# Gated block of relative-bias, forgetting and memory attention heads with output projection

A Trainium2 kernel in raw Bass, and a series of changes to it. Each change is traced through the code, then its result is given.

Each engine runs its own stream inside one `nc.Block()`, and counted semaphores order the streams. Weights arrive in the four-slot ring `raw`; the scalar engine rounds each unit into `whi`, the vector engine forms the remainder `wlo`, and the tensor engine adds three products per tile into the `acc` banks and raises `unit_used`. A body has 32 such units. The first body runs `beside_first` on the scalar, vector and tensor engines, which prepares norms, gains and the bias tiles kept in `bias_dram`, while `pool` computes the inverse square roots. Later bodies interleave an attention group through the `side` banks and views of `group`, and the merge and output loops follow.

## The inputs

The reference program's inputs, by name, type and shape:

~~~text
x: float32 [1, 256, 2048]
mem: float32 [1, 256, 2048]
norm_g: float32 [1, 2048]
mem_norm_g: float32 [1, 2048]
w_in: float32 [1, 2048, 18440]
b_forget: float32 [1, 8]
b_gate: float32 [1, 3, 2048]
rel_bias: float32 [32, 12]
q_norm_a: float32 [1, 128]
k_norm_a: float32 [1, 128]
q_norm_b: float32 [1, 128]
k_norm_b: float32 [1, 128]
q_norm_m: float32 [1, 256]
k_norm_m: float32 [1, 256]
w_mem_kv: float32 [1, 2048, 2048]
w_proj_a: float32 [1, 1536, 2048]
w_proj_b: float32 [1, 1024, 2048]
w_proj_m: float32 [1, 1024, 2048]
w_out: float32 [1, 2048, 2048]
~~~

## The kernel

This version passes the check below. Parts that the changes do not touch are left out, as marked.

~~~python
import math
import numpy as np
import concourse.bass as bass
from concourse import mybir
from concourse.alu_op_type import AluOpType as ALU
F32 = mybir.dt.float32
F32R = mybir.dt.float32r
ACT = mybir.ActivationFunctionType
AX = mybir.AxisListType
P = 128
D = 2048
S = 256
TT = S // P
KT = D // P
CW = 512
A_HEADS, B_HEADS, M_HEADS, HD, MD = 12, 8, 4, 128, 256
AW, BW, MW = A_HEADS * HD, B_HEADS * HD, M_HEADS * MD
A0 = 0
B0 = 4 * AW
F0 = B0 + 4 * BW
M0 = F0 + B_HEADS
G0 = M0 + 2 * MW
NCOLS = G0 + 3 * D
EPS = 1e-6
MASKED = 1e30
LK = 4
UK = 2
RING = 4
CU = KT // UK
BODY_U = 4 * CU
PROJ_K = (MW // P, AW // P, BW // P)
MERGE_U = 3 * CU + sum(PROJ_K) // UK
M_GROUPS = MW // CW
A_GROUPS = AW // CW
B_GROUPS = BW // CW
AB_GROUPS = A_GROUPS + B_GROUPS
GROUPS = M_GROUPS + AB_GROUPS
NCH = D // CW
OZ_M, OZ_A, OZ_B = 0, PROJ_K[0], PROJ_K[0] + PROJ_K[1]
SEG = 3 * P
S_SCORES = (0, 1)
S_PROBT = (9, 10)
S_PV = 14
S_QT, S_KT = 15, 23
S_OZT = 20
U_Z = (2, 3)
U_LOGITS = (3, 5)
U_PROBS = (4, 6)
U_COPY = (12, 13)
U_OZ = (17, 18)
U_SQ = (10, 18)
U_NORM = (13, 21)
U_EVAC = (18, 26)
U_SPLIT = (23, 24)
U_V = (27, 28)
def last_use(slot, n):
    return max(x for x in range(n) if x % RING == slot)
def x_evac(s):
    return {0: (0,), 1: (1, 2), 2: (3, 4), 3: (5, 6), 4: (7,)}.get(s, ())
def hybrid_block(nc, x, mem, norm_g, mem_norm_g, w_in, b_forget, b_gate, rel_bias,
                 q_norm_a, k_norm_a, q_norm_b, k_norm_b, q_norm_m, k_norm_m,
                 w_mem_kv, w_proj_a, w_proj_b, w_proj_m, w_out, consts, onehot, out):
    def sb(name, shape, dt=F32):
        return nc.alloc_sbuf_tensor(name, shape, dt)
# ... lines 65 to 70 left out
    group = sb("group", [P, 8 * 1024])
    def part(at, n):
        return group[:, at:at + n]
    qT = part(0, 1024).rearrange("p (b s) -> p b s", b=4)
    kT = part(1024, 1024).rearrange("p (b s) -> p b s", b=4)
    v_sb = part(2048, 1024).rearrange("p (t c) -> p t c", t=TT)
    silz = part(3072, 1024).rearrange("p (t c) -> p t c", t=TT)
    qn = part(4096, 1024).rearrange("p (t c) -> p t c", t=TT)
    probs = part(5120, 4 * SEG).rearrange("p (h c) -> p h c", h=4)
    probs_m = part(5120, 1024).rearrange("p (h t c) -> p h t c", h=2, t=TT)
    bias = part(5120 + 4 * SEG, 4 * SEG).rearrange("p (h c) -> p h c", h=4)
    mem_sb = part(0, 2 * D).rearrange("p (t c) -> p t c", t=TT)
    waste = part(3 * D, D)
    fbT = part(5120, S)[0:B_HEADS]
    gates = [part(1024 * i, 1024).rearrange("p (t c) -> p t c", t=TT) for i in range(3)]
    merged, product = silz, qn
    gate_b = part(5120 + 4 * SEG, 3 * CW).rearrange("p (i c) -> p i c", i=3)
    res = [part(0, 1024), part(1024, 1024), part(5120, 1024), part(5120 + 4 * SEG, 1024)]
    res = [r.rearrange("p (t c) -> p t c", t=TT) for r in res]
    cst = sb("cst", [P, P + S + S])
    ident = cst[:, 0:P]
    tri = cst[:, P:P + S]
    causal = cst[:, P + S:P + 2 * S]
    oh = sb("oh", [33, SEG])
    rel = sb("rel", [33, A_HEADS])
    dvec = oh[0:A_HEADS, :]
# ... lines 97 to 108 left out
    ssx = sb("ssx", [P, 4])
    msx = sb("msx", [P, 4])
    rsx = sb("rsx", [P, 4])
    hrx = sb("hrx", [P, TT])
    ss = sb("ss", [P, 8])
    ms = sb("ms", [P, 8])
    rs = sb("rs", [P, 8])
    rmin = sb("rmin", [P, 8])
    den = sb("den", [P, 8])
    inv = sb("inv", [P, 8])
    spare = sb("spare", [P, 2])
    rden = sb("rden", [P, 8])
    rel_dram = nc.dram_tensor("rel_by_distance", (A_HEADS, SEG), F32, kind="Internal").ap()
    bias_dram = nc.dram_tensor("bias_tiles", (AB_GROUPS, P, 4, SEG), F32, kind="Internal").ap()
    acc = [[nc.alloc_psum_tensor(f"acc{c}{t}", [P, CW], F32) for t in range(TT)] for c in range(2)]
    side = [nc.alloc_psum_tensor(f"side{i}", [P, CW], F32) for i in range(4)]
    x_banks = side + acc[1] + side[0:2]
    sem = nc.alloc_semaphore
    load_in = [sem(f"load_in{i}") for i in range(RING)]
    x_in = [sem(f"x_in{i}") for i in range(TT)]
    gx_in, mem_in = sem("gx_in"), sem("mem_in")
    ident_in, cst_in = sem("ident_in"), sem("cst_in")
    small_in, wf_in = sem("small_in"), sem("wf_in")
    hi_done, lo_done, unit_used = sem("hi_done"), sem("lo_done"), sem("unit_used")
# ... lines 133 to 138 left out
    qkT_done, qkT_evac = sem("qkT_done"), sem("qkT_evac")
    z_tanh, gains_set = sem("z_tanh"), sem("gains_set")
    bias_in, bias_out = sem("bias_in"), sem("bias_out")
    gb_in, gate_tanh = sem("gb_in"), sem("gate_tanh")
    mixed, mergedT_done, m_hi, m_lo = sem("mixed"), sem("mergedT_done"), sem("m_hi"), sem("m_lo")
    res_in, out_sem = sem("res_in"), sem("out_sem")
    pre = {n: sem("pre_" + n) for n in (
        "half rel gains sumx meanx rootx halfx xT x_hi x_lo wf_hi wf_lo dvec dvec_sb dvec_out "
        "summ meanm rootm mTp mT_hi mT_lo "
        "fbT fbT_sb fb v0 v1 vneg e u ln c1 c2 c3 c4 lf wtri ccol ccol_sb crow fbias").split()}
    def at(n, k):
        return n + k
    x_v = x.rearrange("b (t p) d -> (b t) p d", p=P)
    mem_v = mem.rearrange("b (t p) d -> (b t) p d", p=P)
    out_v = out.rearrange("b (t p) d -> (b p) t d", p=P)
    x_c = x.rearrange("b (t p) d -> (b p) t d", p=P)
    w_in_v = w_in.rearrange("l (p k) n -> (l p) k n", k=KT)
    w_kv_v = w_mem_kv.rearrange("l (p k) n -> (l p) k n", k=KT)
    w_pa = w_proj_a.rearrange("l (k p) n -> (l p) k n", p=P)
# ... lines 158 to 160 left out
    def body_chunks(kind, b):
        if kind == "m":
            return [(w_in_v[:, :, M0:], b * CW), (w_kv_v, b * CW), (w_kv_v[:, :, MW:], b * CW),
                    (w_in_v[:, :, M0 + MW:], b * CW)]
        if kind == "a":
            return [(w_in_v[:, :, A0 + i * AW:], b * CW) for i in range(4)]
        return [(w_in_v[:, :, B0 + i * BW - A_GROUPS * CW:], b * CW) for i in range(4)]
    block = nc.Block()
    with block as block:
        @block.sync
        def _(sp):
# ... lines 172 to 174 left out
            def load(view, col, k, slot):
                sp.dma_start(raw[:, slot], view[:, k:k + LK, bass.ds(col, CW)]).then_inc(load_in[slot], 16)
            def loads(chunks, u0, before):
                i = 0
                for view, col, tiles in chunks:
                    for k in range(0, tiles, LK):
# ... lines 181 to 191 left out
                        if before is None and i == 3:
                            sp.dma_start(cst[:, P:], consts[:, P:]).then_inc(cst_in, 16)
                        i += 1
            def body(kind, b, u0, before):
                loads([(w, c, KT) for w, c in body_chunks(kind, b)], u0, before)
# ... lines 197 to 204 left out
            def merge(n, first, u0, before):
                c = (n - first) * CW
                views = [(w_in_v[:, :, G0 + i * D:], KT) for i in (2, 0, 1)]
                views += [(w_pm, PROJ_K[0]), (w_pa, PROJ_K[1]), (w_pb, PROJ_K[2])]
                loads([(w[:, :, first * CW:], c, tiles) for w, tiles in views], u0, before)
# ... lines 210 to 213 left out
            loads([(w_o, n * CW, KT) for n in range(NCH)], m0 + NCH * MERGE_U, MERGE_U // 2)
        @block.gpsimd
        def _(pool):
            pool.memset(half[:], -0.5).then_inc(pre["half"], 1)
            pool.wait_ge(pre["half"], 1)
            pool.memset(rel[32:33, :], 1.0).then_inc(pre["rel"], 1)
            pool.wait_ge(pre["rel"], 1)
            pool.wait_ge(pre["meanx"], 1)
            pool.tensor_tensor(rsx[:, 0:2], msx[:, 0:2], half[:, 0:2], ALU.pow).then_inc(pre["rootx"], 1)
            for i in range(2 * M_GROUPS):
                pool.wait_ge(means, i + 1)
                pool.tensor_tensor(rs[:, 0:4], ms[:, 0:4], half[:, 0:4], ALU.pow).then_inc(roots, 1)
                if i == 0:
                    pool.wait_ge(pre["meanm"], 1)
                    pool.wait_ge(pre["rootx"], 1)
                    pool.tensor_tensor(rsx[:, 2:4], msx[:, 2:4], half[:, 0:2], ALU.pow).then_inc(pre["rootm"], 1)
            with pool.Fori(2 * M_GROUPS, 2 * GROUPS) as i:
                pool.wait_ge(means, i + 1)
                pool.tensor_tensor(rs[:], ms[:], half[:], ALU.pow).then_inc(roots, 1)
        @block.scalar
        def _(act):
            def hi(u0, s, lc, before=BODY_U):
                ld = s // 2
                slot = ld % RING
                act.wait_ge(load_in[slot], at(16 * lc[slot], 16 * (ld // RING + 1)))
                if s >= RING:
                    act.wait_ge(unit_used, at(u0, s - RING + 1))
                elif not (isinstance(u0, int) and u0 == 0):
                    act.wait_ge(unit_used, at(u0, last_use(s, before) - before + 1))
                act.activation(whi[:, s % RING], raw[:, slot, UK * (s % 2):UK * (s % 2) + UK], ACT.Copy)\
                   .then_inc(hi_done, 1)
# ... lines 245 to 253 left out
            act.dma_start(oh[:], onehot).then_inc(small_in, 16)
            act.dma_start(bf[:], b_forget.to_broadcast([P, B_HEADS])).then_inc(small_in, 16)
            act.wait_ge(gx_in, 32)
            act.activation(spare[:, 0:1], gx[:, 0:1], ACT.Tanh)
            def tokens_hi(j):
                act.wait_ge(pre["xT"], j + 1)
                for i in range(2):
                    k = 2 * j + i
                    o = act.activation(hT[0][:, k], x_banks[j][:, i * S:(i + 1) * S], ACT.Copy, scale=gx[:, k:k + 1])
                o.then_inc(pre["x_hi"], 1)
            def beside_first(s):
                if s in (12, 13):
                    t = s - 12
                    if t:
                        act.wait_ge(pre["summ"], t)
                    act.activation(waste, mem_sb[:, t], ACT.Square, accum_out=ssx[:, 2 + t:3 + t])\
                       .then_inc(pre["summ"], 1)
                if s == 1:
                    with nc.allow_non_contiguous_dma(reason="eight columns, once"):
                        act.dma_start(wf[:], w_in_v[:, :, F0:F0 + B_HEADS]).then_inc(wf_in, 16)
                for r in range(2):
                    for j in range(4):
# ... lines 276 to 285 left out
                if s == 17:
                    act.wait_ge(pre["vneg"], 1)
                    act.activation(ls[3][:], ls[2][:], ACT.Exp).then_inc(pre["e"], 1)
                if s == 15:
                    act.wait_ge(pre["dvec"], 1)
                    act.activation(dvec, side[2][0:A_HEADS, 0:SEG], ACT.Copy).then_inc(pre["dvec_sb"], 1)
                    act.wait_ge(pre["dvec_sb"], 1)
                    act.dma_start(rel_dram, dvec).then_inc(pre["dvec_out"], 16)
                if s == 19:
                    act.wait_ge(pre["u"], 1)
                    act.activation(ls[5][:], ls[4][:], ACT.Ln).then_inc(pre["ln"], 1)
                if s == 18:
                    act.wait_ge(pre["dvec_out"], 16)
                    for g in range(A_GROUPS):
                        for c0, n, d0 in ((0, 2 * P, 0), (P, P, 2 * P)):
                            src = bass.AP(rel_dram.tensor, g * 4 * SEG + P - 1 + c0, [[SEG, 4], [-1, P], [1, n]])
                            act.dma_start(bias_dram[g, :, :, d0:d0 + n].rearrange("p h c -> h p c"), src)\
                               .then_inc(bias_out, 16)
                if s in (27, 31):
                    i = (27, 31).index(s)
                    act.wait_ge(pre["fbias"], i + 1)
                    act.dma_start(bias_dram[A_GROUPS + i], bias).then_inc(bias_out, 16)
            def square(kind, w, c, norm, t):
                act.wait_ge(unit_used, CU * c + CU)
                if isinstance(norm, int) and norm == 1:
                    act.wait_ge(pre["rootm"], 1)
                if isinstance(norm, int) and norm == 0:
                    act.wait_ge(pre["rootx"], 1)
                else:
                    act.wait_ge(qkT_done, at(2 * norm, 0))
                r = t + (TT if kind == "m" and w else 0)
                act.activation(qn[:, t], acc[w][t][:], ACT.Square, scale=rsx[:, r:r + 1]).then_inc(squares, 1)
            def z_post(g, t):
                act.wait_ge(unit_used, BODY_U * g + BODY_U)
                if isinstance(g, int) and g == 0:
                    act.wait_ge(pre["halfx"], 1)
                else:
                    act.wait_ge(ozT_done, at(2 * g, 0))
                act.activation(silz[:, t], acc[1][t][:], ACT.Tanh, scale=hrx[:, t:t + 1]).then_inc(z_tanh, 1)
            def evac(kind, norm, which, bank, g):
# ... lines 326 to 333 left out
                if kind == "m":
                    for i in range(2):
                        o = act.activation(dst[:, 2 * bank + i], ps[:, i * S:(i + 1) * S], ACT.Copy,
                                           scale=(gq, gk)[which][:, AB_GROUPS + i:AB_GROUPS + i + 1])
                else:
                    act.wait_ge(gains_set, at(g, 1 - M_GROUPS))
                    o = act.activation(dst[:, 2 * bank:2 * bank + 2], ps[:], ACT.Copy,
                                       scale=gcur[:, which:which + 1])
                o.then_inc(qkT_evac, 1)
            def exps(kind, a, step):
                act.wait_ge(logits_done, at(2 * a, step + 1))
                if kind == "m":
                    if a > 0:
                        act.wait_ge(pv_done, 2 * a)
                    for t in range(TT):
                        i = 2 * step + t
                        o = act.activation(probs_m[:, step, t], side[step][:, t * S:(t + 1) * S], ACT.Exp,
                                           bias=rmin[:, i:i + 1], scale=-1.0, accum_out=den[:, i:i + 1])
                else:
                    for h in (2 * step, 2 * step + 1):
                        for i, c0, n in ((2 * h, 0, 2 * P), (2 * h + 1, 2 * P, P)):
                            o = act.activation(probs[:, h, c0:c0 + n], probs[:, h, c0:c0 + n], ACT.Exp,
                                               bias=rmin[:, i:i + 1], scale=-1.0, accum_out=den[:, i:i + 1])
                o.then_inc(probs_done, 1)
            def split_oz(k0, a, bank):
                act.wait_ge(ozT_done, at(2 * a, bank + 1))
                act.wait_ge(pre["fb"], 1)
                act.activation(ozT[0][:, bass.ds(k0 + 2 * bank, 2)], side[bank][:], ACT.Copy).then_inc(oz_hi, 1)
            def attention(kind, a, k0, s):
                if s in U_PROBS:
                    exps(kind, a, U_PROBS.index(s))
                if s in U_SPLIT:
                    split_oz(k0, a, U_SPLIT.index(s))
            def body(kind, g, b, lc, attn):
                u0 = g * BODY_U
                for s in range(BODY_U):
                    if attn is None:
                        for j in x_evac(s):
                            tokens_hi(j)
                    hi(u0, s, lc)
                    if attn is None:
                        beside_first(s)
                    else:
                        if s in U_Z:
                            z_post(attn[1], U_Z.index(s))
                        attention(*attn, s)
                    for w in range(2):
                        for t in range(TT):
                            if s == U_SQ[w] + t:
                                square(kind, w, 4 * g + w, 2 * g + w, t)
                            if s == U_EVAC[w] + t:
                                evac(kind, 2 * g + w, w, t, g)
                    if attn is not None and kind == "ab" and s == 11:
                        if not (isinstance(b, int) and b == 0):
                            act.wait_ge(logits_done, at(2 * g, 0))
                            act.dma_start(bias, bias_dram[bass.ds(b, 1)].rearrange("g p h c -> (g p) h c"))\
                               .then_inc(bias_in, 16)
                        else:
                            act.wait_ge(bias_out, 16 * (2 * A_GROUPS + B_GROUPS))
                            act.dma_start(bias, bias_dram[0]).then_inc(bias_in, 16)
            per = 2 * CU // RING
            body("m", 0, 0, [0] * 4, None)
# ... lines 396 to 403 left out
            def merged_split(n, bank):
                act.wait_ge(mergedT_done, at(2 * n, bank + 1))
                act.wait_ge(unit_used, M_GROUPS * BODY_U)
                act.activation(mT[0][:, bass.ds(4 * n + 2 * bank, 2)], side[bank][:], ACT.Copy).then_inc(m_hi, 1)
            def merge(n, attn):
                lc = [base[s] + n * merge_l[s] for s in range(RING)]
                for s in range(MERGE_U):
# ... lines 411 to 417 left out
                    if s == 7:
# ... lines 419 to 423 left out
                        else:
                            act.wait_ge(chunk_taken, 2 * (4 * GROUPS + 6 * n))
                            for i, src in enumerate((2, 0, 1)):
                                act.dma_start(gate_b[:, i], b_gate[0, src:src + 1, bass.ds(n * CW, CW)]
                                              .to_broadcast([P, CW])).then_inc(gb_in, 16)
                    for i in range(3):
                        for t in range(TT):
# ... lines 431 to 455 left out
        def _(dve):
            def lo(u0, s):
                dve.wait_ge(hi_done, at(u0, s + 1))
                dve.tensor_tensor(wlo[:, s % RING], raw[:, (s // 2) % RING, UK * (s % 2):UK * (s % 2) + UK],
                                  whi[:, s % RING].bitcast(F32), ALU.subtract).then_inc(lo_done, 1)
            def chain(name, n, ins):
                ins.then_inc(pre[name], 1)
                dve.wait_ge(pre[name], n)
            for t in range(TT):
# ... lines 465 to 468 left out
                dve.tensor_tensor_reduce(out=waste, in0=xr, in1=xr, scale=1.0, scalar=0.0, op0=ALU.mult,
                                         op1=ALU.add, accum_out=ssx[:, t:t + 1]).then_inc(pre["sumx"], 1)
            dve.wait_ge(gx_in, 32)
            def tokens_lo(j):
                dve.wait_ge(pre["x_hi"], j + 1)
                for i in range(2):
                    k = 2 * j + i
                    o = dve.scalar_tensor_tensor(hT[1][:, k], x_banks[j][:, i * S:(i + 1) * S], gx[:, k:k + 1],
                                                 hT[0][:, k].bitcast(F32), ALU.mult, ALU.subtract)
                o.then_inc(pre["x_lo"], 1)
            def norm_sums(g, norm, kind):
                heads, dim = (4, HD) if kind == "ab" else (2, MD)
                dve.wait_ge(squares, at(2 * norm, 2))
                dve.reduce_sum(ss[:, 0:2 * heads], qn.rearrange("p t (h d) -> p (t h) d", d=dim), AX.X)\
                   .then_inc(sums, 1)
                dve.wait_ge(sums, at(norm, 1))
                dve.tensor_scalar(ms[:, 0:2 * heads], ss[:, 0:2 * heads], 1.0 / dim, EPS, ALU.mult, ALU.add)\
                   .then_inc(means, 1)
            def normalise(kind, norm, w, t):
                heads, dim = (4, HD) if kind == "ab" else (2, MD)
                dve.wait_ge(roots, at(norm, 1))
                if isinstance(norm, int) and norm == 1:
                    dve.wait_ge(pre["rootm"], 1)
                r = rs[:, t * heads:(t + 1) * heads].rearrange("p (h o) -> p h o", o=1).to_broadcast([P, heads, dim])
                x = t + (TT if kind == "m" and w else 0)
                dve.scalar_tensor_tensor(qn[:, t].rearrange("p (h d) -> p h d", d=dim),
                                         acc[w][t][:].rearrange("p (h d) -> p h d", d=dim), rsx[:, x:x + 1], r,
                                         ALU.mult, ALU.mult).then_inc(chunk_taken, 1)
            def silu(g, t):
                dve.wait_ge(z_tanh, at(2 * g, t + 1))
                dve.scalar_tensor_tensor(silz[:, t], silz[:, t], 1.0, acc[1][t][:], ALU.add, ALU.mult)\
                   .then_inc(chunk_taken, 1)
            def logits(kind, a, step):
                dve.wait_ge(scores_done, at(2 * a, step + 1))
                if kind == "m":
                    dve.tensor_reduce(rmin[:, 2 * step:2 * step + 2], side[step][:].rearrange("p (t c) -> p t c", t=TT),
                                      AX.X, ALU.min).then_inc(logits_done, 1)
                    return
                dve.wait_ge(bias_in, at(16 * (a - M_GROUPS), 16))
                dve.wait_ge(pv_done, at(2 * a, 0))
                dve.wait_ge(pre["crow"], 2)
                dve.memset(spare[:, step:step + 1], 0.0)
                for h in (2 * step, 2 * step + 1):
                    for i, c0, n in ((2 * h, 0, 2 * P), (2 * h + 1, 2 * P, P)):
                        o = dve.tensor_tensor_reduce(out=probs[:, h, c0:c0 + n], in0=side[h][:, c0:c0 + n],
                                                     in1=bias[:, h, c0:c0 + n], scale=1.0, scalar=3e38,
                                                     op0=ALU.add, op1=ALU.min, accum_out=rmin[:, i:i + 1])
                o.then_inc(logits_done, 1)
            def copy_probT(kind, a, step):
                dve.wait_ge(probT_done, at(2 * a, step + 1))
                if kind == "m":
                    o = dve.tensor_copy(probs_m[:, step].rearrange("p t c -> p (t c)"), side[step][:])
                else:
                    for h in (2 * step, 2 * step + 1):
                        o = dve.tensor_copy(probs[:, h], side[h][:, 0:SEG])
                o.then_inc(probT_copied, 1)
            def half_inverse(kind, a):
                n = 8 if kind == "ab" else 4
                dve.wait_ge(probs_done, at(2 * a, 2))
                dve.reciprocal(inv[:, 0:n], den[:, 0:n]).then_inc(inv_done, 1)
                dve.wait_ge(inv_done, at(a, 1))
                for t in range(TT):
                    first = t if kind == "m" else 1 - t
                    o = dve.tensor_scalar(rden[:, first:n:2], inv[:, first:n:2], hrx[:, t:t + 1], None, ALU.mult)
                o.then_inc(rden_done, 1)
# ... lines 534 to 550 left out
            def split_oz(k0, a, bank):
                dve.wait_ge(oz_hi, at(2 * a, bank + 1))
                dve.tensor_tensor(ozT[1][:, bass.ds(k0 + 2 * bank, 2)], side[bank][:].rearrange("p (k s) -> p k s", k=2),
                                  ozT[0][:, bass.ds(k0 + 2 * bank, 2)].bitcast(F32), ALU.subtract).then_inc(oz_lo, 1)
            def attention(kind, a, k0, s):
                if s in U_LOGITS:
                    logits(kind, a, U_LOGITS.index(s))
                if s in U_COPY:
                    copy_probT(kind, a, U_COPY.index(s))
                if s == U_COPY[1] + 1:
                    half_inverse(kind, a)
                if s in U_OZ:
                    gate_output(kind, a, U_OZ.index(s))
                if s in U_SPLIT:
                    split_oz(k0, a, U_SPLIT.index(s))
            def forget_bias(i):
                for h in range(4):
                    hh = 4 * i + h
                    ps = side[h // 2]
                    c0 = (h % 2) * S
                    dve.scalar_tensor_tensor(bias[:, h, 0:2 * P], ps[:, c0:c0 + 2 * P], ccol[:, 1, hh:hh + 1],
                                             causal[:, 0:2 * P], ALU.subtract, ALU.add)
                    o = dve.scalar_tensor_tensor(bias[:, h, 2 * P:], ps[:, c0:c0 + P], ccol[:, 0, hh:hh + 1],
                                                 causal[:, P:], ALU.subtract, ALU.add)
                o.then_inc(pre["fbias"], 1)
            def forget_rows(i):
                for h in range(4):
                    hh = 4 * i + h
                    dve.tensor_scalar(probs[:, h, 0:2 * P], tri, ls[7][:, 0, hh:hh + 1], None, ALU.mult)
                    o = dve.tensor_scalar(probs[:, h, 2 * P:], tri[:, 0:P], ls[7][:, 1, hh:hh + 1], None, ALU.mult)
                o.then_inc(pre["wtri"], 1)
            def beside_first(s):
                if s == 4:
                    dve.wait_ge(pre["sumx"], TT)
                    dve.tensor_scalar(msx[:, 0:2], ssx[:, 0:2], 1.0 / D, EPS, ALU.mult, ALU.add)\
                       .then_inc(pre["meanx"], 1)
                    dve.wait_ge(small_in, 16 * 9)
                    for i in range(AB_GROUPS):
                        c = 0 if i < A_GROUPS else 2
                        dve.tensor_scalar(gq[:, i:i + 1], gains[:, c:c + 1], -HD ** -0.5, None, ALU.mult)
                        dve.tensor_copy(gk[:, i:i + 1], gains[:, c + 1:c + 2])
                    dve.tensor_scalar(gq[:, AB_GROUPS:], gains[:, 4:6], -MD ** -0.5, None, ALU.mult)
                    dve.tensor_copy(gk[:, AB_GROUPS:], gains[:, 6:8]).then_inc(pre["gains"], 1)
                if s == 14:
                    dve.wait_ge(pre["summ"], TT)
                    dve.tensor_scalar(msx[:, 2:4], ssx[:, 2:4], 1.0 / D, EPS, ALU.mult, ALU.add)\
                       .then_inc(pre["meanm"], 1)
                if s == 8:
                    dve.wait_ge(pre["rootx"], 1)
                    dve.tensor_scalar(hrx[:], rsx[:, 0:2], 0.5, None, ALU.mult).then_inc(pre["halfx"], 1)
                if s == 9:
                    dve.wait_ge(pre["wf_hi"], 1)
                    dve.tensor_tensor(wf_lo, wf[:], wf_hi.bitcast(F32), ALU.subtract).then_inc(pre["wf_lo"], 1)
                for r in range(2):
                    for j in range(4):
# ... lines 606 to 613 left out
                if s == 14:
                    dve.wait_ge(pre["fbT"], 1)
                    dve.tensor_copy(fbT, side[0][0:B_HEADS, 0:S]).then_inc(pre["fbT_sb"], 1)
                if s == 16:
                    dve.wait_ge(pre["fb"], 1)
                    for t in range(TT):
                        o = dve.scalar_tensor_tensor(ls[0][:, t], side[1][:, t * B_HEADS:(t + 1) * B_HEADS],
                                                     rsx[:, t:t + 1], bf[:], ALU.mult, ALU.add)
                    chain("v0", 1, o)
                    chain("v1", 1, dve.tensor_scalar(ls[1][:], ls[0][:], -1.0, None, ALU.mult))
                    dve.tensor_tensor(ls[2][:], ls[0][:], ls[1][:], ALU.min).then_inc(pre["vneg"], 1)
                if s == 18:
                    dve.wait_ge(pre["e"], 1)
                    dve.tensor_scalar(ls[4][:], ls[3][:], 1.0, None, ALU.add).then_inc(pre["u"], 1)
                if s == 20:
                    dve.wait_ge(pre["ln"], 1)
                    chain("c2", 1, dve.tensor_scalar(ls[1][:], ls[4][:], -1.0, None, ALU.add))
                    chain("c2", 2, dve.tensor_tensor(ls[2][:], ls[3][:], ls[1][:], ALU.subtract))
                    chain("c2", 3, dve.reciprocal(ls[6][:], ls[4][:]))
                    chain("c2", 4, dve.tensor_tensor(ls[1][:], ls[2][:], ls[6][:], ALU.mult))
                    chain("c2", 5, dve.tensor_tensor(ls[2][:], ls[1][:], ls[5][:], ALU.add))
                    chain("c2", 6, dve.tensor_scalar(ls[6][:], ls[0][:], 0.0, None, ALU.min))
                    chain("c2", 7, dve.tensor_tensor(ls[7][:], ls[6][:], ls[2][:], ALU.subtract))
                    dve.tensor_copy(ls[3][:], ls[7][:]).then_inc(pre["lf"], 1)
                    dve.wait_ge(pre["lf"], 1)
                    dve.wait_ge(cst_in, 16)
                    dve.wait_ge(pre["summ"], TT)
                    forget_rows(0)
                if s == 23:
                    dve.wait_ge(pre["ccol"], 1)
                    dve.tensor_copy(ccol[:].rearrange("p t h -> p (t h)"), side[0][:, 0:TT * B_HEADS])\
                       .then_inc(pre["ccol_sb"], 1)
                if s == 26:
                    dve.wait_ge(pre["crow"], 1)
                    dve.wait_ge(pre["ccol_sb"], 1)
                    forget_bias(0)
                if s == 27:
                    forget_rows(1)
                if s == 31:
                    dve.wait_ge(pre["crow"], 2)
                    dve.wait_ge(bias_out, 16 * (2 * A_GROUPS + 1))
                    forget_bias(1)
            def body(kind, g, attn, b=None):
                u0 = g * BODY_U
                for s in range(BODY_U):
                    if attn is None:
                        for j in x_evac(s):
                            tokens_lo(j)
                    lo(u0, s)
                    if s == 9 and kind == "ab":
                        dve.wait_ge(qkT_evac, at(4 * g, 0))
                        dve.wait_ge(pre["gains"], 1)
                        dve.tensor_copy(gcur[:, 0:1], gq[:, bass.ds(b, 1)])
                        dve.tensor_copy(gcur[:, 1:2], gk[:, bass.ds(b, 1)]).then_inc(gains_set, 1)
                    if attn is None:
                        beside_first(s)
                    else:
                        for t in range(TT):
                            if s == U_Z[t] + 1:
                                silu(attn[1], t)
                        attention(*attn, s)
                    for w in range(2):
                        if s == U_SQ[w] + 1:
                            norm_sums(g, 2 * g + w, kind)
                        for t in range(TT):
                            if s == U_NORM[w] + t:
                                normalise(kind, 2 * g + w, w, t)
                    if s in U_V:
                        t = U_V.index(s)
                        dve.wait_ge(unit_used, at(u0, 3 * CU))
                        if attn is not None:
                            dve.wait_ge(pv_done, at(2 * g, 0))
                        else:
                            dve.wait_ge(pre["summ"], TT)
                        r = t + (TT if kind == "m" else 0)
                        dve.tensor_scalar(v_sb[:, t], acc[0][t][:], rsx[:, r:r + 1], None, ALU.mult)\
                           .then_inc(chunk_taken, 1)
# ... lines 691 to 697 left out
            def mix_last(n, t, c):
                dve.wait_ge(unit_used, m0 + n * MERGE_U + MERGE_U)
                dve.wait_ge(gate_tanh, at(6 * n, 6))
                dve.wait_ge(mixed, at(4 * n, 2))
                dve.scalar_tensor_tensor(product[:, t], gates[2][:, t], 1.0, acc[1][t][:], ALU.add, ALU.mult)\
                   .then_inc(chunk_taken, 1)
                dve.wait_ge(chunk_taken, at(2 * c, t + 1))
                dve.tensor_tensor(merged[:, t], merged[:, t], product[:, t], ALU.add).then_inc(mixed, 1)
            def merged_split(n, bank):
                dve.wait_ge(m_hi, at(2 * n, bank + 1))
                dve.tensor_tensor(mT[1][:, bass.ds(4 * n + 2 * bank, 2)], side[bank][:].rearrange("p (k s) -> p k s", k=2),
                                  mT[0][:, bass.ds(4 * n + 2 * bank, 2)].bitcast(F32), ALU.subtract).then_inc(m_lo, 1)
            def merge(n, attn):
                u0, c = m0 + n * MERGE_U, c0 + 6 * n
                for s in range(MERGE_U):
# ... lines 713 to 733 left out
                    if s in (30, 31):
# ... lines 735 to 741 left out
                        dve.scalar_tensor_tensor(merged[:, t], gates[0][:, t], 1.0, acc[1][t][:],
                                                 ALU.add, ALU.mult).then_inc(chunk_taken, 1)
                    if s in (36, 37):
                        t = s - 36
                        dve.wait_ge(unit_used, at(u0, MERGE_U - PROJ_K[2] // UK))
                        dve.wait_ge(gate_tanh, at(6 * n, 4))
                        dve.scalar_tensor_tensor(product[:, t], gates[1][:, t], 1.0, acc[0][t][:],
                                                 ALU.add, ALU.mult).then_inc(chunk_taken, 1)
                        dve.wait_ge(chunk_taken, at(2 * c, 9 + t))
                        dve.tensor_tensor(merged[:, t], merged[:, t], product[:, t], ALU.add).then_inc(mixed, 1)
            merge(0, ("ab", GROUPS - 1, OZ_A + 4 * (AB_GROUPS - 1)))
            with dve.Fori(1, NCH) as n:
# ... lines 754 to 756 left out
            def result(n, t):
                dve.wait_ge(unit_used, u0 + (n + 1) * CU)
                dve.wait_ge(res_in, 16 * NCH)
                dve.scalar_tensor_tensor(res[n][:, t], acc[n % 2][t][:], 0.5, res[n][:, t], ALU.mult, ALU.add)\
                   .then_inc(chunk_taken, 1)
# ... lines 762 to 772 left out
        def _(pe):
            def unit(u0, s, x_pair, k, banks, first, last):
                pe.wait_ge(lo_done, at(u0, s + 1))
                for j in range(UK):
                    for t in range(TT):
                        tok = slice(t * P, (t + 1) * P)
                        hi, lo = x_pair[0][:, k + j, tok], x_pair[1][:, k + j, tok]
                        pe.matmul(banks[t][:], hi, whi[:, s % RING, j], start=first and j == 0, stop=False)
                        pe.matmul(banks[t][:], hi, wlo[:, s % RING, j], start=False, stop=False)
                        o = pe.matmul(banks[t][:], lo, whi[:, s % RING, j], start=False, stop=last and j == UK - 1)
                o.then_inc(unit_used, 1)
            def chunk_free(c):
                pe.wait_ge(chunk_taken, at(2 * c, -2))
            def transposes(banks, src, done):
                for blk in range(4):
                    for t in range(TT):
                        c0 = (blk % 2) * S + t * P
                        o = pe.transpose(banks[blk // 2][:, c0:c0 + P], src[:, t, blk * P:(blk + 1) * P], ident)
                    if blk % 2:
                        o.then_inc(done, 1)
            def scores(kind, a, step):
                pe.wait_ge(qkT_evac, at(4 * a, 4))
                if isinstance(a, int) and a == 0:
                    pe.wait_ge(pre["fbias"], 2)
                else:
                    pe.wait_ge(oz_lo, at(2 * a, 0))
                if kind == "m":
                    for t in range(TT):
                        for i in range(2):
                            o = pe.matmul(side[step][:, t * S:(t + 1) * S], qT[:, 2 * step + i, t * P:(t + 1) * P],
                                          kT[:, 2 * step + i], start=i == 0, stop=i == 1)
                else:
                    for h in (2 * step, 2 * step + 1):
                        pe.matmul(side[h][:, 0:S], qT[:, h, P:S], kT[:, h], start=True, stop=True)
                        o = pe.matmul(side[h][:, S:SEG], qT[:, h, 0:P], kT[:, h, 0:P], start=True, stop=True)
                o.then_inc(scores_done, 1)
            def probT(kind, a, step):
# ... lines 810 to 866 left out
            def beside_first(s):
# ... lines 868 to 882 left out
                if s == 12:
                    pe.wait_ge(pre["mT_lo"], 8)
                    pe.wait_ge(pre["wf_lo"], 1)
                    for k in range(KT):
# ... lines 887 to 889 left out
                        o = pe.matmul(dst, wf_lo[:, k], hT[0][:, k], start=False, stop=k == KT - 1)
                    o.then_inc(pre["fbT"], 1)
                if s == 13:
                    pe.wait_ge(small_in, 16 * 9)
# ... lines 894 to 896 left out
                if s == 15:
                    pe.wait_ge(pre["fbT_sb"], 1)
                    for t in range(TT):
                        o = pe.transpose(side[1][:, t * B_HEADS:(t + 1) * B_HEADS], fbT[:, t * P:(t + 1) * P],
                                         ident[0:B_HEADS, 0:B_HEADS])
                    o.then_inc(pre["fb"], 1)
                    pe.wait_ge(pre["dvec_sb"], 1)
                if s == 22:
                    pe.wait_ge(cst_in, 16)
                    pe.wait_ge(pre["lf"], 1)
                    pe.matmul(side[0][:, 0:B_HEADS], tri[:, 0:P], ls[7][:, 0], start=True, stop=True)
                    pe.matmul(side[0][:, B_HEADS:2 * B_HEADS], tri[:, P:S], ls[7][:, 0], start=True, stop=False)
                    pe.matmul(side[0][:, B_HEADS:2 * B_HEADS], tri[:, 0:P], ls[7][:, 1], start=False, stop=True)\
                      .then_inc(pre["ccol"], 1)
                if s in (24, 29):
                    i = (24, 29).index(s)
                    pe.wait_ge(pre["wtri"], i + 1)
                    pe.wait_ge(*((pre["ccol_sb"], 1) if i == 0 else (pre["fbias"], 1)))
                    for h in range(4):
                        c0 = (h % 2) * S
                        pe.matmul(side[h // 2][:, c0:c0 + S], tri[:, P:S], probs[:, h, 0:S], start=True, stop=False)
                        o = pe.matmul(side[h // 2][:, c0 + P:c0 + S], tri[:, P:S], probs[:, h, S:SEG],
                                      start=False, stop=True)
                    o.then_inc(pre["crow"], 1)
            def body(kind, g, attn):
                u0 = g * BODY_U
                for s in range(BODY_U):
                    w = s // CU
                    if attn is None:
                        beside_first(s)
                    else:
                        attention(*attn, s)
                    for i in range(2):
                        if s == (S_QT, S_KT)[i]:
                            pe.wait_ge(chunk_taken, at(8 * g, 2 * i + 2))
                            if attn is not None:
                                pe.wait_ge(probT_copied, at(2 * g, 0))
                            if i or attn is not None:
                                pe.wait_ge(qkT_evac, at(4 * g, 2 * i))
                            transposes(side[2:4], qn, qkT_done)
                    if s % CU == 0 and (attn is not None or w >= 2):
                        chunk_free(4 * g + w)
                    if attn is None and s < CU:
                        pe.wait_ge(pre["x_lo"], s + 1)
                    x_pair = hT
                    if kind == "m" and w in (1, 2):
                        x_pair = mT
                        if attn is None and s == CU:
                            pe.wait_ge(pre["mT_lo"], 4)
                        if attn is None and s == CU + CU // 2:
                            pe.wait_ge(pre["mT_lo"], 8)
                    unit(u0, s, x_pair, UK * (s % CU), acc[w % 2], s % CU == 0, s % CU == CU - 1)
# ... lines 949 to 984 left out
_INS = ["x", "mem", "norm_g", "mem_norm_g", "w_in", "b_forget", "b_gate", "rel_bias", "q_norm_a", "k_norm_a",
# ... lines 986 to 1003 left out
def kernel(**inputs):
# ... lines 1005 to 1012 left out
    for name, value in named:
        a = _np.ascontiguousarray(value)
        arrays[f"in_{name}_dram"] = a
        args.append(nc.dram_tensor(f"in_{name}_dram", a.shape, _mybir.dt.from_np(a.dtype), kind="ExternalInput").ap())
    out = nc.dram_tensor("out_dram", (1, S, D), F32, kind="ExternalOutput").ap()
# ... lines 1018 to 1021 left out
~~~

## The check

Each version is built for the chip and then run in the instruction-level simulator with its race detector on. The run must end, and the outputs must be finite and agree with the reference within bounds. A version can fail by a data race (a PSUM bank conflict among them), a semaphore race, a deadlock, NaN or inf, wrong values, a read of memory that it has not written, or a refusal by the build. The simulator fills memory that was never written with NaN and refuses most reads of bytes that still belong to an earlier tile.

## Change 1, to the kernel above

~~~diff
--- before.py
+++ after.py
@@ -220,13 +220,12 @@
             pool.wait_ge(pre["rel"], 1)
             pool.wait_ge(pre["meanx"], 1)
             pool.tensor_tensor(rsx[:, 0:2], msx[:, 0:2], half[:, 0:2], ALU.pow).then_inc(pre["rootx"], 1)
+            pool.wait_ge(pre["meanm"], 1)
+            pool.wait_ge(pre["rootx"], 1)
+            pool.tensor_tensor(rsx[:, 2:4], msx[:, 2:4], half[:, 0:2], ALU.pow).then_inc(pre["rootm"], 1)
             for i in range(2 * M_GROUPS):
                 pool.wait_ge(means, i + 1)
                 pool.tensor_tensor(rs[:, 0:4], ms[:, 0:4], half[:, 0:4], ALU.pow).then_inc(roots, 1)
-                if i == 0:
-                    pool.wait_ge(pre["meanm"], 1)
-                    pool.wait_ge(pre["rootx"], 1)
-                    pool.tensor_tensor(rsx[:, 2:4], msx[:, 2:4], half[:, 0:2], ALU.pow).then_inc(pre["rootm"], 1)
             with pool.Fori(2 * M_GROUPS, 2 * GROUPS) as i:
                 pool.wait_ge(means, i + 1)
                 pool.tensor_tensor(rs[:], ms[:], half[:], ALU.pow).then_inc(roots, 1)
~~~

The change moves the `pool` instruction that raises `msx[:, 2:4]` to the power -0.5 into `rsx[:, 2:4]`, with its waits on `pre["meanm"]` and `pre["rootx"]`, ahead of the loop that serves `means` and `roots`. Two things are to be checked: whether `rsx[:, 2:4]` is written before `square` and `normalise` read it, and whether the vector engine reaches its `pre["meanm"]` increment without needing a `roots` increment that follows it.

`square` and `normalise` read `rsx` at column `t + TT` when `kind` is "m" and `w` is 1, first at norm 1. Both then wait for `pre["rootm"]` at 1, which the moved instruction raises once `rsx[:, 2:4]` is written. Neither of them can read ahead of that write.

The vector engine raises `pre["meanm"]` in `beside_first` at `s == 14`. One pass earlier, at `s == 13`, `U_NORM[0] + t` equals 13 for `t` 0, so the first body calls `normalise` for norm 0. Its first wait is for `roots` at `at(norm, 1)`, which is 1.

`roots` is raised inside the `pool` loop, and that loop now stands behind `pool.wait_ge(pre["meanm"], 1)`. `norm_sums` did raise `means` to 1 at `s == 11`, but `pool` has not come to that wait. The circle closes: the vector engine at 13 needs `roots` 1, `pool` needs `pre["meanm"]` 1, and that increment lies at the vector engine's 14. Its `lo` for unit 14 never runs, so the tensor engine stops at `lo_done` 15.

Verdict: it deadlocks.

Result: the version deadlocked.

~~~text
DeadlockException: Deadlock detected!
simulate(): machine quiescent with 46 timeline(s) still parked — deadlock:
  core 0 I-2171: parked on SemWait { wait: SyncWait { sync_type: semaphore, id: 131, ant_name: Some("roots"), wait_mode: sem_ge_imm, wait_value: Some(1), wait_reg: None }, receive_overhead_ns: 7 }
  core 0 I-2173: parked on DeviceAcquire { device: Engine { engine: DVE, component: WAIT_STAGE }, role: OTHER, parts: DeviceParts { mask: 65535, mode: 0 } }
  core 0 I-2175: parked on DeviceAcquire { device: Engine { engine: DVE, component: WAIT_STAGE }, role: OTHER, parts: DeviceParts { mask: 65535, mode: 0 } }
  core 0 I-2177: parked on DeviceAcquire { device: Engine { engine: DVE, component: WAIT_STAGE }, role: OTHER, parts: DeviceParts { mask: 65535, mode: 0 } }
[cut]
~~~

## Change 2, to the kernel above

~~~diff
--- before.py
+++ after.py
@@ -345,6 +345,8 @@
                 if kind == "m":
                     if a > 0:
                         act.wait_ge(pv_done, 2 * a)
+                    else:
+                        act.wait_ge(bias_out, 16 * (2 * A_GROUPS + B_GROUPS))
                     for t in range(TT):
                         i = 2 * step + t
                         o = act.activation(probs_m[:, step, t], side[step][:, t * S:(t + 1) * S], ACT.Exp,
@@ -506,7 +508,6 @@
                     return
                 dve.wait_ge(bias_in, at(16 * (a - M_GROUPS), 16))
                 dve.wait_ge(pv_done, at(2 * a, 0))
-                dve.wait_ge(pre["crow"], 2)
                 dve.memset(spare[:, step:step + 1], 0.0)
                 for h in (2 * step, 2 * step + 1):
                     for i, c0, n in ((2 * h, 0, 2 * P), (2 * h + 1, 2 * P, P)):
~~~

The change removes the wait on `pre["crow"]` from `logits` and makes `exps` wait for the full `bias_out` count when `kind` is "m" and `a` is 0. Two things are to be checked: whether every write of `probs` in `logits` follows the matmuls in `beside_first` that read `probs`, and whether all DMAs counted in `bias_out` can complete before that wait in `exps`.

The matmuls at `s in (24, 29)` read `probs` and raise `pre["crow"]` on the last one of each set. The Trainium skill's TensorE page states that matmuls end in program order, so a count of 2 covers every one of these reads. The vector engine itself waits `dve.wait_ge(pre["crow"], 2)` at `s == 31` of the first body, before `forget_bias(1)`. `logits` is called from `attention`, in a body with `attn` set or in a merge, all behind the first body in that same stream, and the skill's PSUM page calls the vector queue strict FIFO. Its writes of `probs` therefore follow the matmuls without a second wait.

`A_GROUPS` is 3 and `B_GROUPS` is 2, so the new wait asks for 16 * 8 = 128. At `s == 18` the scalar engine issues 3 * 2 DMAs, and at 27 and 31 one each: 8 DMAs of 16. All belong to the first body, while `exps` is called in bodies with `attn` set. When the wait is reached, the eight are issued and the two `pre["fbias"]` waits among them are already passed. Nothing later feeds them, so the count reaches 128.

Verdict: it passes the check.

Result: the version passed the check.

## Change 3, on top of change 2

~~~diff
--- before.py
+++ after.py
@@ -82,6 +82,7 @@
     mem_sb = part(0, 2 * D).rearrange("p (t c) -> p t c", t=TT)
     waste = part(3 * D, D)
     fbT = part(5120, S)[0:B_HEADS]
+    cT = part(5120, S)[0:B_HEADS]
     gates = [part(1024 * i, 1024).rearrange("p (t c) -> p t c", t=TT) for i in range(3)]
     merged, product = silz, qn
     gate_b = part(5120 + 4 * SEG, 3 * CW).rearrange("p (i c) -> p i c", i=3)
@@ -119,6 +120,7 @@
     spare = sb("spare", [P, 2])
     rden = sb("rden", [P, 8])
     rel_dram = nc.dram_tensor("rel_by_distance", (A_HEADS, SEG), F32, kind="Internal").ap()
+    crow_dram = nc.dram_tensor("forget_sums", (B_HEADS, S), F32, kind="Internal").ap()
     bias_dram = nc.dram_tensor("bias_tiles", (AB_GROUPS, P, 4, SEG), F32, kind="Internal").ap()
     acc = [[nc.alloc_psum_tensor(f"acc{c}{t}", [P, CW], F32) for t in range(TT)] for c in range(2)]
     side = [nc.alloc_psum_tensor(f"side{i}", [P, CW], F32) for i in range(4)]
@@ -145,7 +147,7 @@
     pre = {n: sem("pre_" + n) for n in (
         "half rel gains sumx meanx rootx halfx xT x_hi x_lo wf_hi wf_lo dvec dvec_sb dvec_out "
         "summ meanm rootm mTp mT_hi mT_lo "
-        "fbT fbT_sb fb v0 v1 vneg e u ln c1 c2 c3 c4 lf wtri ccol ccol_sb crow fbias").split()}
+        "fbT fbT_sb fb v0 v1 vneg e u ln c1 c2 c3 c4 lf ccol ccol_sb crow_sb crow_out crow_in fbias").split()}
     def at(n, k):
         return n + k
     x_v = x.rearrange("b (t p) d -> (b t) p d", p=P)
@@ -301,10 +303,18 @@
                             src = bass.AP(rel_dram.tensor, g * 4 * SEG + P - 1 + c0, [[SEG, 4], [-1, P], [1, n]])
                             act.dma_start(bias_dram[g, :, :, d0:d0 + n].rearrange("p h c -> h p c"), src)\
                                .then_inc(bias_out, 16)
-                if s in (27, 31):
-                    i = (27, 31).index(s)
-                    act.wait_ge(pre["fbias"], i + 1)
-                    act.dma_start(bias_dram[A_GROUPS + i], bias).then_inc(bias_out, 16)
+                if s == 25:
+                    act.wait_ge(pre["crow_sb"], 1)
+                    act.dma_start(crow_dram, cT).then_inc(pre["crow_out"], 16)
+                if s == 27:
+                    act.wait_ge(pre["crow_out"], 16)
+                    for i in range(B_GROUPS):
+                        act.dma_start((bias, probs)[i][:, :, 0:S], crow_dram[4 * i:4 * i + 4].rearrange("(o h) c -> o h c", o=1)
+                                      .to_broadcast([P, 4, S])).then_inc(pre["crow_in"], 16)
+                if s == 31:
+                    for i in range(B_GROUPS):
+                        act.wait_ge(pre["fbias"], 2 * i + 2)
+                        act.dma_start(bias_dram[A_GROUPS + i], (bias, probs)[i]).then_inc(bias_out, 16)
             def square(kind, w, c, norm, t):
                 act.wait_ge(unit_used, CU * c + CU)
                 if isinstance(norm, int) and norm == 1:
@@ -636,24 +646,16 @@
                     chain("c2", 6, dve.tensor_scalar(ls[6][:], ls[0][:], 0.0, None, ALU.min))
                     chain("c2", 7, dve.tensor_tensor(ls[7][:], ls[6][:], ls[2][:], ALU.subtract))
                     dve.tensor_copy(ls[3][:], ls[7][:]).then_inc(pre["lf"], 1)
-                    dve.wait_ge(pre["lf"], 1)
-                    dve.wait_ge(cst_in, 16)
-                    dve.wait_ge(pre["summ"], TT)
-                    forget_rows(0)
                 if s == 23:
                     dve.wait_ge(pre["ccol"], 1)
                     dve.tensor_copy(ccol[:].rearrange("p t h -> p (t h)"), side[0][:, 0:TT * B_HEADS])\
                        .then_inc(pre["ccol_sb"], 1)
-                if s == 26:
-                    dve.wait_ge(pre["crow"], 1)
+                    dve.tensor_copy(cT, side[1][0:B_HEADS, 0:S]).then_inc(pre["crow_sb"], 1)
+                if s in (29, 30):
+                    dve.wait_ge(pre["crow_in"], 16 * B_GROUPS)
                     dve.wait_ge(pre["ccol_sb"], 1)
-                    forget_bias(0)
-                if s == 27:
-                    forget_rows(1)
-                if s == 31:
-                    dve.wait_ge(pre["crow"], 2)
-                    dve.wait_ge(bias_out, 16 * (2 * A_GROUPS + 1))
-                    forget_bias(1)
+                    dve.wait_ge(cst_in, 16)
+                    forget_bias(s - 29)
             def body(kind, g, attn, b=None):
                 u0 = g * BODY_U
                 for s in range(BODY_U):
@@ -794,7 +796,7 @@
             def scores(kind, a, step):
                 pe.wait_ge(qkT_evac, at(4 * a, 4))
                 if isinstance(a, int) and a == 0:
-                    pe.wait_ge(pre["fbias"], 2)
+                    pe.wait_ge(pre["crow_sb"], 1)
                 else:
                     pe.wait_ge(oz_lo, at(2 * a, 0))
                 if kind == "m":
@@ -907,18 +909,10 @@
                     pe.wait_ge(pre["lf"], 1)
                     pe.matmul(side[0][:, 0:B_HEADS], tri[:, 0:P], ls[7][:, 0], start=True, stop=True)
                     pe.matmul(side[0][:, B_HEADS:2 * B_HEADS], tri[:, P:S], ls[7][:, 0], start=True, stop=False)
-                    pe.matmul(side[0][:, B_HEADS:2 * B_HEADS], tri[:, 0:P], ls[7][:, 1], start=False, stop=True)\
+                    pe.matmul(side[0][:, B_HEADS:2 * B_HEADS], tri[:, 0:P], ls[7][:, 1], start=False, stop=True)
+                    pe.matmul(side[1][0:B_HEADS, 0:S], ls[7][:, 0], tri, start=True, stop=False)
+                    pe.matmul(side[1][0:B_HEADS, P:S], ls[7][:, 1], tri[:, 0:P], start=False, stop=True)\
                       .then_inc(pre["ccol"], 1)
-                if s in (24, 29):
-                    i = (24, 29).index(s)
-                    pe.wait_ge(pre["wtri"], i + 1)
-                    pe.wait_ge(*((pre["ccol_sb"], 1) if i == 0 else (pre["fbias"], 1)))
-                    for h in range(4):
-                        c0 = (h % 2) * S
-                        pe.matmul(side[h // 2][:, c0:c0 + S], tri[:, P:S], probs[:, h, 0:S], start=True, stop=False)
-                        o = pe.matmul(side[h // 2][:, c0 + P:c0 + S], tri[:, P:S], probs[:, h, S:SEG],
-                                      start=False, stop=True)
-                    o.then_inc(pre["crow"], 1)
             def body(kind, g, attn):
                 u0 = g * BODY_U
                 for s in range(BODY_U):
~~~

The change computes the forget sums as rows in `side[1]`, sends them through `cT` and `crow_dram` into `bias` and `probs`, and drops the `forget_rows` calls and `crow` matmuls. Two things are to be checked: whether `forget_bias` reads the rows that `crow_in` announces and writes the buffers stored to `bias_dram`, and whether its `pre["fbias"]` increments reach each count the scalar engine awaits.

The new DMAs put the rows into `bias` and `probs` and raise `pre["crow_in"]` to 32, but the body of `forget_bias` is untouched. It still reads `side[h // 2]` and writes `bias[:, h, ...]` for both values of `i`. The call at `s == 29` writes `bias[:, 0, 0:2 * P]` first, and the call at `s == 30` writes the same bytes again.

In the version it starts from, the second call waited for `bias_out` at 16 * 7, which lay behind the first call's `pre["fbias"]`. The second call's own waits now are `pre["crow_in"]`, `pre["ccol_sb"]` and `cst_in`, all raised by work that precedes the first call. The `hi_done` wait in `lo` for unit 30 goes back through `unit_used` 27 to `lo` for unit 26, which also precedes the first call. Nothing tells the vector engine that its earlier write has finished, so the second write of `bias` is a data race. A chip would be harmed too: the store of `bias` waits for a count of 2, when the second call has overwritten the first group.

There is a second fault: each call adds 1 to `pre["fbias"]`, giving 2, while the scalar engine awaits 2 and then 4. The race comes first, because count 2 itself needs the second call.

Verdict: it fails with a data race.

Result: the version failed with a data race.

~~~text
RaceCondition: Single-core race (core 0)
WRITE(group) without proper synchronization with prior op WRITE(group) which is DVE instruction #109, but this WRITE is only synchronized with DVE instructions through #103.
Prior Instruction I-2264 : DVE TensorScalarPtr wait:S[cst_in]>=16 out=[dt.float32@group_set+6656:[[8192, 128], [1, 256]]] in=[dt.float32@side0_set:[[512, 128], [1, 256]], dt.float32@ccol_set+8:[[16, 128], [1, 1]], dt.float32@cst_set+384:[[640, 128], [1, 256]]] op0=AluOpType.subtract reverse0=False op1=AluOpType.add reverse1=False apply_transpose=False is_tensor_scalar_addr=False is_scalar_tensor_tensor=True is_tensor_tensor_scan=False negate_second_output=False 
[cut]
~~~
